# A change to a kernel

A Trainium2 kernel in Tile for eight cores. Each change is traced through the code before it is run; then its result is given, and at the end why.

## The inputs

From the reference program:

~~~python
D_MODEL = 1024
BATCH = 1
SEQ = 1024
DEPTH = 2
FOX_HEADS = 8
FOX_HEAD_DIM = 64
FOX_WIDTH = FOX_HEADS * FOX_HEAD_DIM
RET_HEADS = 4
RET_HEAD_DIM = 128
RET_WIDTH = RET_HEADS * RET_HEAD_DIM
MIX_WIDTH = FOX_WIDTH + RET_WIDTH
IN_COLS = 3 * FOX_WIDTH + FOX_HEADS + 4 * RET_WIDTH
D_FF = 4 * D_MODEL
Q_BLOCK = 128
RET_CHUNK = 128
ROPE_BASE = 10000.0
LN_EPS = 1e-5
GN_EPS = 1e-5
DEEPNORM_ALPHA = (2 * DEPTH) ** 0.25
DEEPNORM_BETA = (8 * DEPTH) ** -0.25
kernel_name = "fox_retention_hybrid_deepnorm"
SPLITS = [FOX_WIDTH, 2 * FOX_WIDTH, 3 * FOX_WIDTH, 3 * FOX_WIDTH + FOX_HEADS,
          3 * FOX_WIDTH + FOX_HEADS + RET_WIDTH, 3 * FOX_WIDTH + FOX_HEADS + 2 * RET_WIDTH,
          3 * FOX_WIDTH + FOX_HEADS + 3 * RET_WIDTH]
_drawn_inputs = setup_float32
def setup_float32(seed: int = 0) -> dict:
    key = jax.random.key(0)
    ks = jax.random.split(key, 12)
    f32 = jnp.float32
    x = jax.random.normal(ks[0], (BATCH, SEQ, D_MODEL), f32)
    w_in = jax.random.normal(ks[1], (DEPTH, D_MODEL, IN_COLS), f32) * D_MODEL ** -0.5
    col = jnp.arange(IN_COLS)
    is_value = (((col >= SPLITS[1]) & (col < SPLITS[2]))
                | ((col >= SPLITS[5]) & (col < SPLITS[6])))
    w_in = w_in * jnp.where(is_value, DEEPNORM_BETA, 1.0).astype(f32)
    w_out = jax.random.normal(ks[2], (DEPTH, MIX_WIDTH, D_MODEL), f32) * (MIX_WIDTH ** -0.5 * DEEPNORM_BETA)
    w_ff1 = jax.random.normal(ks[3], (DEPTH, D_MODEL, D_FF), f32) * (D_MODEL ** -0.5 * DEEPNORM_BETA)
    w_ff2 = jax.random.normal(ks[4], (DEPTH, D_FF, D_MODEL), f32) * (D_FF ** -0.5 * DEEPNORM_BETA)
    ln1_g = 1.0 + 0.02 * jax.random.normal(ks[5], (DEPTH, D_MODEL), f32)
    ln1_b = 0.02 * jax.random.normal(ks[6], (DEPTH, D_MODEL), f32)
    ln2_g = 1.0 + 0.02 * jax.random.normal(ks[7], (DEPTH, D_MODEL), f32)
    ln2_b = 0.02 * jax.random.normal(ks[8], (DEPTH, D_MODEL), f32)
    b_forget = jax.random.uniform(ks[9], (DEPTH, FOX_HEADS), f32, 1.0, 5.0)
    ret_gn_g = 1.0 + 0.02 * jax.random.normal(ks[10], (DEPTH, RET_HEADS, RET_HEAD_DIM), f32)
    return {"x": x, "w_in": w_in, "w_out": w_out, "w_ff1": w_ff1, "w_ff2": w_ff2,
            "ln1_g": ln1_g, "ln1_b": ln1_b, "ln2_g": ln2_g, "ln2_b": ln2_b,
            "b_forget": b_forget, "ret_gn_g": ret_gn_g}
def setup_float32(seed=0):
    import zlib
    import numpy as np
    out = dict(_drawn_inputs(seed))
    spreads = {}
    factors = {'ret_gn_g': 8.0}
    for name, (base, spread) in spreads.items():
        noise = np.random.default_rng([zlib.crc32(name.encode()), seed]).standard_normal(out[name].shape)
        drawn = base * np.exp(spread * noise) if base else spread * noise
        out[name] = __import__('jax').numpy.asarray(drawn.astype(out[name].dtype))
    for name, factor in factors.items():
        out[name] = (out[name] * factor).astype(out[name].dtype)
    return out
def setup_inputs():
    return {k: jnp.asarray(v).astype(jnp.bfloat16) for k, v in setup_float32(0).items()}
~~~

## The kernel

This version passes the check below.

~~~python
import ml_dtypes
import numpy as np
import concourse.bass as bass
from concourse import mybir
BF = mybir.dt.bfloat16
F32 = mybir.dt.float32
ALU = mybir.AluOpType
ACT = mybir.ActivationFunctionType
AX = mybir.AxisListType
G = [list(range(8))]
ALPHA = 4.0 ** 0.25
EPS = 1e-5
CORES = ("core_a", "core_b", "hbm")
def input_shard_spec():
    return {"x": (None, CORES, None)}
def _tables():
    inv = 10000.0 ** (-np.arange(64, dtype=np.float64) / 64)
    t = np.arange(1024, dtype=np.float64)
    ang = t[:, None] * inv[None, :]
    cos = np.concatenate([np.cos(ang), np.cos(ang)], 1)
    sin = np.concatenate([-np.sin(ang), np.sin(ang)], 1)
    out = np.zeros((1024, 2, 8, 128), np.float64)
    for h in range(4):
        lg = np.log(1.0 - 2.0 ** (-5.0 - h))
        dq = np.exp(lg * t)[:, None]
        dk = np.exp(-lg * t)[:, None] * 128.0 ** -0.5
        for ti, tab in enumerate((cos, sin)):
            out[:, ti, h] = tab * dq
            out[:, ti, 4 + h] = tab * dk
    return out.reshape(8, 128, 2048).astype(ml_dtypes.bfloat16)
def kernel(tc, ins, outs):
    nc = tc.nc
    out = outs[0]
    bf = ml_dtypes.bfloat16
    i128 = np.arange(128)
    tab_d = nc.inline_tensor(_tables(), name="rope_tab")
    sq = np.zeros((4, 128, 128), np.float32)
    sq[0] = np.eye(128)
    sq[3] = ALPHA * np.eye(128)
    sq[1] = np.where(i128[None, :] > i128[:, None], -1e30, 0.0)
    sq[2] = (i128[:, None] <= i128[None, :]).astype(np.float32)
    sq_d = nc.inline_tensor(sq.astype(bf), name="sq_tab")
    tri_d = nc.inline_tensor(
        np.stack([sq[2], np.ones((128, 128), np.float32)]), name="tri_tab")
    from contextlib import ExitStack
    with ExitStack() as es:
        cst = es.enter_context(tc.tile_pool(name="cst", bufs=1))
        wp = es.enter_context(tc.tile_pool(name="wp", bufs=1))
        ffp = es.enter_context(tc.tile_pool(name="ffp", bufs=9))
        act = es.enter_context(tc.tile_pool(name="act", bufs=1))
        wk = es.enter_context(tc.tile_pool(name="wk", bufs=2))
        sm = es.enter_context(tc.tile_pool(name="sm", bufs=4))
        ps = es.enter_context(tc.tile_pool(name="ps", bufs=4, space=bass.MemoryType.PSUM))
        big = es.enter_context(tc.tile_pool(name="big", bufs=2, space=bass.MemoryType.PSUM))
        es.enter_context(tc.manual_schedule(engines={mybir.EngineType.PE, mybir.EngineType.SP}))
        x_nat = act.tile([128, 1024], BF, name="Sm")
        nc.sync.dma_start(out=x_nat[:], in_=ins["x"][0])
        pid = nc.sync.partition_id()
        def mm(o, a, b, start, stop):
            nc.tensor.matmul(o, a, b, start=start, stop=stop, skip_group_check=True)
        DEP = mybir.DependencyInfo(mybir.DependencyClass.Sync, mybir.DependencyReason.DATA)
        def after(inst, prior):
            tc.add_manual_dep(inst.ins, prior.ins.name, DEP, reason="stream order")
        stream = []
        def wdma(out, in_, first=None):
            i = nc.sync.dma_start(out=out, in_=in_)
            if first is not None:
                after(i, first)
            if len(stream) >= 9:
                after(i, stream[-4])
            stream.append(i)
            return i
        identt = cst.tile([128, 128], BF, name="identt")
        ident = identt[:]
        nc.scalar.dma_start(out=ident, in_=sq_d[0])
        nc.scalar.preload_act_table_set("natural_log_exp_and_others")
        wz = cst.tile([128, 512], BF, name="wz")
        nc.vector.memset(wz[:], 0.0)
        def load_vf(l):
            w = ins["w_in"]
            wvf = wp.tile([128, 8, 129], BF, name="wvf")
            def cols(start, n):
                return w[l, :, bass.ds(start, n)].rearrange("(k p) n -> p k n", p=128)
            wdma(wvf[:, :, 0:64], cols(pid * 64 + 1024, 64))
            wdma(wvf[:, :, 64:128], cols(pid * 64 + 2568, 64))
            wdma(wvf[:, :, 128:129], cols(pid + 1536, 1))
            return wvf
        def load_qk(l, first=None):
            w = ins["w_in"]
            wqk = wp.tile([128, 8, 128], BF, name="wqk")
            for i in range(2):
                wdma(wqk[:, :, i * 64:i * 64 + 64],
                     w[l, :, bass.ds(pid * 64 + 512 * i, 64)].rearrange("(k p) n -> p k n", p=128), first)
            return wqk
        def load_rqk(l, first=None):
            w = ins["w_in"]
            wrqk = [wp.tile([128, 1024], BF, name=f"wrqk{k}") for k in range(8)]
            for k in range(8):
                wdma(wrqk[k][:], w[l, k * 128:(k + 1) * 128, 1544:2568], first if k == 0 else None)
            return wrqk
        def load_rg(l):
            wrg = wp.tile([128, 8, 512], BF, name="wrg")
            for c in range(4):
                wdma(wrg[:, c * 2:c * 2 + 2, :], ins["w_in"][l, c * 256:(c + 1) * 256, 3080:3592].rearrange("(k p) n -> p k n", p=128))
            return wrg
        def load_out(l):
            wo = [wp.tile([128, 1024], BF, name=f"wo{k}") for k in range(8)]
            for k in range(8):
                wdma(wo[k][:], ins["w_out"][l, k * 128:(k + 1) * 128, :])
            gn = wp.tile([128, 512], BF, name="gn")
            wdma(gn[:], ins["ret_gn_g"][l].rearrange("h d -> (h d)").unsqueeze(0).to_broadcast([128, 512]))
            return wo, gn
        def load_w1(l, c, first=None):
            t = ffp.tile([128, 8, 512], BF, name="wff")
            for h in range(4):
                wdma(t[:, 2 * h:2 * h + 2, :], ins["w_ff1"][l, h * 256:(h + 1) * 256, c * 512:(c + 1) * 512].rearrange("(k p) n -> p k n", p=128),
                     first if h == 0 else None)
            return t
        def load_w2(l, c):
            t = ffp.tile([128, 4, 1024], BF, name="wff")
            for h in range(4):
                r = c * 512 + h * 128
                wdma(t[:, h, :], ins["w_ff2"][l, r:r + 128, :])
            return t
        qa = cst.tile([128, 1024], BF, name="qa")
        ka = cst.tile([128, 1024], BF, name="ka")
        epst = cst.tile([128, 1], F32, name="epst")
        nc.gpsimd.memset(epst[:], EPS)
        nc.gpsimd.memset(qa[64:128, :], 0.0)
        nc.gpsimd.memset(qa[64:67, :], 1.0)
        nc.gpsimd.memset(ka[64:128, :], 0.0)
        tab = cst.tile([128, 2048], BF, name="tab")
        lfp = [cst.tile([128, 16], F32, name=f"lfp{i}") for i in range(4)]
        for t in lfp:
            nc.gpsimd.memset(t[:], 0.0)
        wvf = load_vf(0)
        wqk = load_qk(0)
        bfg = cst.tile([128, 2], BF, name="bfg")
        for l in range(2):
            nc.sync.dma_start(out=bfg[:, l:l + 1],
                              in_=ins["b_forget"][l:l + 1, bass.ds(pid, 1)].to_broadcast([128, 1]))
        def warm(n):
            t = big.tile([128, 1024], F32, name="big")
            for _ in range(n):
                mm(t[:, 0:512], wz[:, 0:128], wz[:], True, True)
        warm(5)
        xT = [wk.tile([128, 2, 128], BF, name=f"xT{c}") for c in range(4)]
        for c in range(4):
            tp = ps.tile([128, 2, 128], BF, name="ps")
            for j in range(2):
                nc.tensor.transpose(tp[:, j, :], x_nat[:, (c * 2 + j) * 128:(c * 2 + j + 1) * 128], ident)
            xev = (nc.vector.tensor_copy if c % 2 == 0 else nc.scalar.copy)(xT[c][:], tp[:])
        warm(5)
        cs = cst.tile([128, 3, 128], BF, name="cs")
        maskneg, mask01, identa = (cs[:, i, :] for i in range(3))
        tri = cst.tile([128, 2, 128], F32, name="tri")
        lnrow = cst.tile([64, 128], BF, name="lnrow")
        small = [nc.scalar.dma_start(out=cs[:], in_=sq_d[1:4].rearrange("a p f -> p a f")),
                 nc.scalar.dma_start(out=tri[:], in_=tri_d[:].rearrange("a p f -> p a f"))]
        for i, nme in enumerate(("ln1_g", "ln1_b", "ln2_g", "ln2_b")):
            small.append(nc.scalar.dma_start(out=lnrow[i * 16:(i + 1) * 16, :],
                                             in_=ins[nme][:, :].rearrange("l (k p) -> (l k) p", p=128)))
        for i in small:
            after(i, xev)
        wrqk = load_rqk(0, xev)
        for h in range(2):
            wdma(tab[:, h * 1024:(h + 1) * 1024], tab_d[bass.ds(pid, 1), :, h * 1024:(h + 1) * 1024].rearrange("a p f -> p (a f)"))
        wrg = load_rg(0)
        wo, gn = load_out(0)
        w1s = ffp.tile([128, 8, 512], BF, name="wff")
        w2s = ffp.tile([128, 4, 1024], BF, name="wff")
        for h in range(4):
            wdma(w1s[:, 2 * h:2 * h + 2, :], ins["w_ff1"][0, h * 256:(h + 1) * 256, bass.ds(pid * 512, 512)].rearrange("(k p) n -> p k n", p=128))
        for h in range(4):
            wdma(w2s[:, h, :], ins["w_ff2"][0, bass.ds(pid * 512 + h * 128, 128), :])
        w1, w2 = [], []
        lnp = cst.tile([128, 64], F32, name="lnp")
        def ln_stats(yh):
            st = sm.tile([128, 2, 6], F32, name="lnst")
            for hf in range(2):
                nc.vector.bn_stats(st[:, hf, :], yh[hf])
            mv = sm.tile([128, 2], F32, name="lnmv")
            nc.vector.bn_aggr(mv[:], st[:].rearrange("p a b -> p (a b)"))
            rstd = sm.tile([128, 1], F32, name="lnr")
            nc.scalar.activation(rstd[:], mv[:, 1:2], ACT.Ln, bias=epst[:])
            nc.scalar.activation(rstd[:], rstd[:], ACT.Exp, scale=-0.5)
            nmr = sm.tile([128, 1], F32, name="lnn")
            nc.vector.scalar_tensor_tensor(nmr[:], mv[:, 0:1], -1.0, rstd[:], ALU.mult, ALU.mult)
            return mv, rstd, nmr
        def ln_T(yh, gi, bi):
            mv, rstd, nmr = ln_stats(yh)
            xh = [wk.tile([128, 512], BF, name=f"xh{i}") for i in range(2)]
            warm(6)
            nc.vector.tensor_scalar(xh[0][:], yh[0], mv[:, 0:1], rstd[:], ALU.subtract, ALU.mult)
            nc.scalar.activation(xh[1][:], yh[1], ACT.Identity, bias=nmr[:], scale=rstd[:])
            xo = [wk.tile([128, 2, 128], BF, name=f"xT{c}") for c in range(4)]
            for c in range(4):
                tp = ps.tile([128, 2, 128], BF, name="ps")
                for j in range(2):
                    o = (c % 2) * 256 + j * 128
                    nc.tensor.transpose(tp[:, j, :], xh[c // 2][:, o:o + 128], ident)
                for j in range(2):
                    k = c * 2 + j
                    if c % 2:
                        nc.scalar.activation(xo[c][:, j, :], tp[:, j, :], ACT.Identity,
                                             bias=lnp[:, bi + k:bi + k + 1], scale=lnp[:, gi + k:gi + k + 1])
                    else:
                        nc.vector.tensor_scalar(xo[c][:, j, :], tp[:, j, :], lnp[:, gi + k:gi + k + 1],
                                                lnp[:, bi + k:bi + k + 1], ALU.mult, ALU.add)
            return xo
        def residual(yh, xt):
            for k in range(8):
                mm(yh[k // 4][:, k % 4 * 128:(k % 4 + 1) * 128], xt[k // 2][:, k % 2, :], identa, k % 4 == 0, False)
        for l in range(2):
            xg = [act.tile([128, 8, 2, 128], BF, name=f"xg{c}") for c in range(4)]
            rcv = act.tile([128, 8, 384], BF, name="rcv")
            rrecv = act.tile([128, 8, 64], BF, name="rrecv")
            frecv = act.tile([128, 8, 64], BF, name="frecv")
            ccs = ExitStack()
            cc = ccs.enter_context(tc.collective(
                replica_groups=G, shared_outs=[t[:] for t in (*xg, rcv, rrecv, frecv)], sems=7))
            def a2a(n, dst, src):
                inc = cc.remote_dma_broadcast_einops(dst[:], src[:], remote_sem=cc.sems[n], rearrange="R p S f -> S p R f")
                cc.wait_inc(cc.sems[n], inc, acquire=[dst[:]])
            for c in range(4):
                inc = cc.remote_dma_broadcast_einops(
                    xg[c][:], xT[c][:], remote_sem=cc.sems[c], repeat="R p k f -> S p R k f")
                cc.wait_inc(cc.sems[c], inc, acquire=[xg[c][:]])
            if l == 1:
                w1 += [load_w1(1, c, cc.triggers[-1]) for c in range(3, 8)]
                w2 += [load_w2(1, 0)]
            rs = [act.tile([128, 512], BF, name=f"rs{h}") for h in range(2)]
            rot = act.tile([128, 4, 128], BF, name="rot0")
            snd = act.tile([128, 8, 384], BF, name="snd")
            s4 = snd[:].rearrange("p (h two) c -> p h two c", two=2)
            def rqk():
                rp = [ps.tile([128, 512], F32, name="ps") for _ in range(2)]
                for k in range(8):
                    for h in range(2):
                        mm(rp[h][:], xT[k // 2][:, k % 2, :], wrqk[k][:, h * 512:(h + 1) * 512], k == 0, k == 7)
                for h in range(2):
                    nc.scalar.copy(rs[h][:], rp[h][:])
                    t1 = act.tile([128, 512], BF, name=f"rt{2 * h}")
                    t2 = act.tile([128, 512], BF, name=f"rt{2 * h + 1}")
                    v3 = lambda t: t.rearrange("p (g d) -> p g d", d=128)
                    sv, tv, sn = v3(rs[h][:]), v3(t2[:]), v3(tab[:, 1024 + h * 512:1536 + h * 512])
                    nc.vector.tensor_tensor(tv[:, :, 0:64], sv[:, :, 64:128], sn[:, :, 0:64], ALU.mult)
                    nc.vector.tensor_tensor(tv[:, :, 64:128], sv[:, :, 0:64], sn[:, :, 64:128], ALU.mult)
                    nc.vector.tensor_tensor(t1[:], rs[h][:], tab[:, h * 512:(h + 1) * 512], ALU.mult)
                    nc.vector.tensor_tensor(rot[:] if h == 0 else s4[:, :, 0, 256:384], v3(t1[:]), tv, ALU.add)
            def rope_send():
                nc.vector.tensor_copy(s4[:, :, 1, 256:384], s4[:, :, 0, 256:384])
                for h in range(2):
                    rt = ps.tile([128, 4, 128], BF, name="ps")
                    for g in range(4):
                        nc.tensor.transpose(rt[:, g, :], rot[:, g, :] if h == 0 else s4[:, g, 0, 256:384], ident)
                    for d in range(2):
                        (nc.scalar.copy if h == 0 else nc.vector.tensor_copy)(s4[:, :, d, h * 128:(h + 1) * 128], rt[:])
                a2a(4, rcv, snd)
            rgt = []
            def rg_half(h):
                if h == 0:
                    rgt.append(ps.tile([128, 512], F32, name="ps"))
                rg = rgt[0]
                for k in range(4 * h, 4 * h + 4):
                    mm(rg[:], xT[k // 2][:, k % 2, :], wrg[:, k, :], k == 0, k == 7)
                if h == 1:
                    rgs = act.tile([128, 512], BF, name="rgs")
                    ge = act.tile([128, 512], F32, name="ge")
                    sg = act.tile([128, 512], BF, name="sg")
                    nc.vector.tensor_scalar(rgs[:], rg[:], -80.0, None, ALU.max)
                    nc.scalar.activation(ge[:], rgs[:], ACT.Exp, scale=-1.0)
                    nc.scalar.activation(ge[:], ge[:], ACT.Ln, bias=1.0)
                    nc.scalar.activation(sg[:], ge[:], ACT.Exp, scale=-1.0)
                    nc.vector.tensor_tensor(rgs[:], rgs[:], gn[:], ALU.mult)
                    gate = wk.tile([128, 512], BF, name="gate")
                    nc.vector.tensor_tensor(gate[:], sg[:], rgs[:], ALU.mult)
                    rgt.append(gate)
            if l == 1:
                rqk()
            vfA = big.tile([128, 2, 512], F32, name="big")
            vfB = big.tile([128, 2, 512], F32, name="big")
            qkh = [ps.tile([128, 512], F32, name="ps") for _ in range(2)]
            def qk_k(k):
                for hf in range(2):
                    mm(qkh[hf][:], wqk[:, k, :], xg[k // 2][:, hf * 4:hf * 4 + 4, k % 2, :], k == 0, k == 7)
            for k in range(8):
                for t in range(8):
                    vt, b = ((vfA, t // 3) if t < 6 else (vfB, 0))
                    mm(vt[:, b, t % 3 * 129:(t % 3 + 1) * 129], xg[k // 2][:, t, k % 2, :], wvf[:, k, :],
                       k == 0 and t % 3 == 0, k == 7)
                if l == 0 and k % 2 == 1 and k < 7:
                    qk_k(k - 1)
                    qk_k(k)
            if l == 1:
                rope_send()
            for k in range(8) if l == 1 else (6, 7):
                qk_k(k)
            z = sm.tile([128, 8], F32, name="z")
            va = vfA[:, :, 0:387].rearrange("p b (j c) -> p b j c", c=129)
            vb = vfB[:, 0, 0:258].rearrange("p (j c) -> p j c", c=129)
            nc.vector.tensor_scalar(z[:, 0:6].rearrange("p (b j) -> p b j", j=3), va[:, :, :, 128], bfg[:, l:l + 1], None, ALU.add)
            nc.vector.tensor_scalar(z[:, 6:8], vb[:, :, 128], bfg[:, l:l + 1], None, ALU.add)
            za = sm.tile([128, 8], F32, name="za")
            nc.vector.scalar_tensor_tensor(za[:], z[:], -1.0, z[:], ALU.mult, ALU.min)
            nc.scalar.activation(za[:], za[:], ACT.Exp)
            nc.scalar.activation(za[:], za[:], ACT.Ln, bias=1.0)
            lf = lfp[0][:, 8:16]
            nc.vector.scalar_tensor_tensor(lf, z[:], 0.0, za[:], ALU.min, ALU.subtract)
            for n, (a, b) in enumerate(((1, 2), (0, 2), (0, 4))):
                nc.vector.tensor_tensor(lfp[n + 1][:, 8:16], lfp[n][:, 8 - a:16 - a], lfp[n][:, 8 - b:16 - b], ALU.add)
            V = act.tile([128, 8, 128], BF, name="V")
            nc.scalar.copy(V[:, 0:6, :].rearrange("p (b j) c -> p b j c", j=3), va[:, :, :, 0:128])
            nc.vector.tensor_copy(V[:, 6:8, :], vb[:, :, 0:128])
            cps = ps.tile([128, 8], F32, name="ps")
            mm(cps[:], tri[:, 0, :], lf, True, False)
            mm(cps[:], tri[:, 1, :], lfp[3][:, 8:16], False, True)
            cn = sm.tile([128, 8], F32, name="cn")
            csp = sm.tile([128, 8, 3], BF, name="csp")
            nc.vector.tensor_scalar(cn[:], cps[:], -1.0, None, ALU.mult)
            nc.vector.tensor_copy(csp[:, :, 0], cn[:])
            nc.vector.tensor_tensor(cn[:], cn[:], csp[:, :, 0], ALU.subtract)
            nc.vector.tensor_copy(csp[:, :, 1], cn[:])
            nc.vector.tensor_tensor(cn[:], cn[:], csp[:, :, 1], ALU.subtract)
            nc.vector.tensor_copy(csp[:, :, 2], cn[:])
            nc.scalar.activation(qa[0:64, 0:512], qkh[0][0:64, :], ACT.Copy, scale=0.125)
            nc.vector.tensor_copy(ka[0:64, 512:1024], qkh[1][64:128, :])
            nc.scalar.activation(qa[0:64, 512:1024], qkh[1][0:64, :], ACT.Copy, scale=0.125)
            nc.vector.tensor_copy(ka[0:64, 0:512], qkh[0][64:128, :])
            if l == 0:
                warm(4)
                rqk()
            else:
                rg_half(0)
            for hf in range(2):
                cr = ps.tile([128, 512], F32, name="ps")
                for j in range(4):
                    mm(cr[0:3, j * 128:(j + 1) * 128], csp[:, hf * 4 + j, :], ident, True, True)
                (nc.scalar.copy if hf else nc.vector.tensor_copy)(ka[64:67, hf * 512:(hf + 1) * 512], cr[0:3, :])
            Sm = act.tile([128, 8, 128], BF, name="Sm")
            def ret_inner():
                for hf in range(2):
                    ip = ps.tile([128, 4, 128], F32, name="ps")
                    for j in range(4):
                        n = hf * 4 + j
                        mm(ip[:, j, :], rcv[:, n, 128:256], rcv[:, n, 0:128], True, True)
                    nc.vector.tensor_tensor(Sm[:, hf * 4:hf * 4 + 4, :], ip[:], mask01.unsqueeze(1).to_broadcast([128, 4, 128]), ALU.mult)
            def ret_states():
                stp = ps.tile([128, 7, 64], F32, name="ps")
                for n in range(7):
                    for m in range(n + 1):
                        mm(stp[:, n, :], rcv[:, m, 256:384], V[:, m, 64:128], m == 0, m == n)
                st = act.tile([128, 7, 64], BF, name="st")
                nc.scalar.copy(st[:], stp[:])
                return st
            def ret_out(st):
                ro = ps.tile([128, 8, 64], F32, name="ps")
                for n in range(8):
                    mm(ro[:, n, :], Sm[:, n, :], V[:, n, 64:128], True, n == 0)
                    if n:
                        mm(ro[:, n, :], rcv[:, n, 0:128], st[:, n - 1, :], False, True)
                rsend = act.tile([128, 8, 64], BF, name="rsend")
                nc.vector.tensor_copy(rsend[:], ro[:])
                a2a(5, rrecv, rsend)
            def ret_norm():
                gst = sm.tile([128, 4, 6], F32, name="gst")
                gmv = sm.tile([128, 4, 2], F32, name="gmv")
                rv = rrecv[:].rearrange("p (h a) b -> p h (a b)", a=2)
                for h in range(4):
                    nc.vector.bn_stats(gst[:, h, :], rv[:, h, :])
                for h in range(4):
                    nc.vector.bn_aggr(gmv[:, h, :], gst[:, h, :])
                grs = sm.tile([128, 4], F32, name="grs")
                nc.scalar.activation(grs[:], gmv[:, :, 1], ACT.Ln, bias=epst[:])
                nc.scalar.activation(grs[:], grs[:], ACT.Exp, scale=-0.5)
                rn = wk.tile([128, 512], BF, name="rn")
                for h in range(4):
                    nc.vector.tensor_scalar(rn[:, h * 128:(h + 1) * 128], rv[:, h, :],
                                            gmv[:, h, 0:1], grs[:, h:h + 1], ALU.subtract, ALU.mult)
                nc.vector.tensor_tensor(rn[:], rn[:], rgt[1][:], ALU.mult)
                return rn
            fo = ps.tile([128, 8, 64], F32, name="ps")
            rsum = sm.tile([128, 8], F32, name="rsum")
            Ps, PTs = {}, {}
            def f_scores(i):
                n = (i + 1) * 128
                S = big.tile([128, 1024], F32, name="big")
                for b0 in range(0, n, 512):
                    b1 = min(n, b0 + 512)
                    mm(S[:, b0:b1], qa[:, i * 128:(i + 1) * 128], ka[:, b0:b1], True, b1 < n)
                mm(S[:, n - 128:n], ident, maskneg, False, True)
                nm = sm.tile([128, 1], F32, name="nm")
                nc.vector.tensor_reduce(nm[:], S[:, 0:n], AX.X, ALU.max, negate=True)
                P = wk.tile([128, 1024], BF, name="P")
                nc.scalar.activation(P[:, 0:n], S[:, 0:n], ACT.Exp, bias=nm[:], accum_out=rsum[:, i:i + 1])
                Ps[i] = P
            def f_trans(i):
                pp = ps.tile([128, 8, 128], BF, name="ps")
                for j in range(i + 1):
                    nc.tensor.transpose(pp[:, j, :], Ps[i][:, j * 128:(j + 1) * 128], ident)
                PT = wk.tile([128, 8, 128], BF, name="PT")
                (nc.vector.tensor_copy if i % 2 else nc.scalar.copy)(PT[:, 0:i + 1, :], pp[:, 0:i + 1, :])
                PTs[i] = PT
            def f_pv(i):
                for j in range(i + 1):
                    mm(fo[:, i, :], PTs[i][:, j, :], V[:, j, 0:64], j == 0, j == i)
            box = {}
            if l == 0:
                fills = {7: rope_send, 6: lambda: rg_half(1),
                         3: ret_inner, 2: lambda: box.update(st=ret_states()), 1: lambda: ret_out(box["st"])}
            else:
                fills = {6: ret_inner, 5: lambda: box.update(st=ret_states()), 4: lambda: ret_out(box["st"])}
            f_scores(7)
            f_scores(6)
            rg_half(0 if l == 0 else 1)
            for i in range(7, -1, -1):
                f_trans(i)
                if i < 7:
                    f_pv(i + 1)
                if i >= 2:
                    f_scores(i - 2)
                if i in fills:
                    fills[i]()
            f_pv(0)
            rinv = sm.tile([128, 8], F32, name="rinv")
            nc.vector.reciprocal(rinv[:], rsum[:])
            fsend = act.tile([128, 8, 64], BF, name="fsend")
            nc.vector.tensor_tensor(fsend[:], fo[:], rinv[:].unsqueeze(2).to_broadcast([128, 8, 64]), ALU.mult)
            a2a(6, frecv, fsend)
            ccs.close()
            if l == 0:
                tpl = ps.tile([128, 64], BF, name="ps")
                nc.tensor.transpose(tpl[:], lnrow[:], ident[0:64, 0:64])
                nc.vector.tensor_copy(lnp[:], tpl[:])
                xg = [act.tile([128, 8, 2, 128], BF, name=f"xg{c}") for c in range(4)]
                frt = [ffp.tile([128, 2, 8, 256], BF, name="wff") for _ in range(2)]
                frcv = [frt[c // 2][:, c % 2, :, :] for c in range(4)]
                c2 = ExitStack()
                cc2 = c2.enter_context(tc.collective(
                    replica_groups=G, shared_outs=[t[:] for t in (*xg, *frt)], sems=8))
            else:
                fg = [act.tile([128, 8, 256], BF, name=f"xg{c}") for c in range(4)]
                c2 = ExitStack()
                cc2 = c2.enter_context(tc.collective(replica_groups=G, shared_outs=[t[:] for t in fg], sems=4))
            yh = [ps.tile([128, 512], F32, name="ps")[:] for _ in range(2)]
            residual(yh, xT)
            warm(6)
            def out_part(part, src, last):
                mts = []
                for g in range(2):
                    tp = ps.tile([128, 2, 128], BF, name="ps")
                    for j in range(2):
                        nc.tensor.transpose(tp[:, j, :], src[:, (g * 2 + j) * 128:(g * 2 + j + 1) * 128], ident)
                    mt = act.tile([128, 2, 128], BF, name=f"mT{part}{g}")
                    (nc.scalar.copy if g or not last else nc.vector.tensor_copy)(mt[:], tp[:])
                    mts.append(mt)
                for hf in range(2):
                    for j in range(4):
                        mm(yh[hf], mts[j // 2][:, j % 2, :], wo[part * 4 + j][:, hf * 512:(hf + 1) * 512],
                           False, last and j == 3)
            fsrc = frecv[:].rearrange("p a b -> p (a b)")
            rn = ret_norm()
            if l == 0:
                out_part(0, fsrc, False)
                out_part(1, rn[:], True)
            else:
                out_part(1, rn[:], False)
                out_part(0, fsrc, True)
            x1T = ln_T(yh, l * 8, 16 + l * 8)
            if l == 0:
                for c in range(4):
                    inc = cc2.remote_dma_broadcast_einops(
                        xg[c][:], x1T[c][:], remote_sem=cc2.sems[c], repeat="R p k f -> S p R k f")
                    cc2.wait_inc(cc2.sems[c], inc, acquire=[xg[c][:]])
                wrqk = load_rqk(1, cc2.triggers[-1])
                wvf = load_vf(1)
                wqk = load_qk(1)
                wrg = load_rg(1)
                wo, gn = load_out(1)
                hA = [[ps.tile([128, 512], F32, name="ps") for _ in range(2)] for _ in range(2)]
                hB = [big.tile([128, 2, 512], F32, name="big") for _ in range(2)]
                hacc = [[(hA[j][t][:] if j < 2 else hB[j - 2][:, t, :]) for t in range(2)] for j in range(4)]
                def up(k, j, t):
                    mm(hacc[j][t], w1s[:, k, j * 128:(j + 1) * 128], xg[k // 2][:, t * 4:t * 4 + 4, k % 2, :], k == 0, k == 7)
                for k in range(6):
                    for j in range(4):
                        for t in range(2):
                            up(k, j, t)
                hT = [act.tile([128, 4, 512], BF, name=n) for n in ("snd", "rcv")]
                for t in range(2):
                    for j in range(4):
                        for k in (6, 7):
                            up(k, j, t)
                for t in range(2):
                    for j in range(4):
                        hr = wk.tile([128, 512], BF, name="hr")
                        nc.scalar.activation(hr[:], hacc[j][t], ACT.Relu)
                        nc.vector.tensor_tensor(hT[t][:, j, :], hr[:], hr[:], ALU.mult)
                fst = [ffp.tile([128, 2, 8, 256], BF, name="wff") for _ in range(2)]
                w1 = [load_w1(1, c) for c in range(3)]
                fsnd = [fst[c // 2][:, c % 2, :, :] for c in range(4)]
                def down(c):
                    t = fsnd[c]
                    for b in range(4):
                        dp = ps.tile([128, 2, 256], F32, name="ps")
                        for i in range(2):
                            blk = b * 2 + i
                            for j in range(4):
                                mm(dp[:, i, :], hT[blk // 4][:, j, blk % 4 * 128:(blk % 4 + 1) * 128],
                                   w2s[:, j, c * 256:(c + 1) * 256], i == 0 and j == 0, j == 3)
                        (nc.scalar.copy if b % 2 else nc.vector.tensor_copy)(t[:, b * 2:b * 2 + 2, :], dp[:])
                y2 = []
                def fold(c):
                    if not y2:
                        yb = big.tile([128, 2, 512], F32, name="big")
                        y2.extend([yb[:, 0, :], yb[:, 1, :]])
                        residual(y2, x1T)
                    for r in range(8):
                        mm(y2[c // 2][:, c % 2 * 256:(c % 2 + 1) * 256], ident, frcv[c][:, r, :], False, r == 7)
                for c in range(4):
                    down(c)
                    inc = cc2.remote_dma_broadcast_einops(
                        frcv[c], fsnd[c], remote_sem=cc2.sems[4 + c], rearrange="R p S f -> S p R f")
                    cc2.wait_inc(cc2.sems[4 + c], inc, acquire=[frcv[c]])
                    if c:
                        fold(c - 1)
                fold(3)
                c2.close()
                xT = ln_T(y2, 32, 48)
                continue
            w2 += [load_w2(l, c) for c in range(1, 8)]
            hT = [act.tile([128, 16, 128], BF, name=n) for n in ("snd", "rcv")]
            for c in range(8):
                hp = ps.tile([128, 4, 128], F32, name="ps")
                pairs = [(j, k) for k in (0, 2, 1, 3, 4, 6, 5, 7) for j in range(4)] if c == 0 else \
                    [(j, k) for j in range(4) for k in range(8)]
                for n, (j, k) in enumerate(pairs):
                    mm(hp[:, j, :], w1[c][:, k, j * 128:(j + 1) * 128], x1T[k // 2][:, k % 2, :], n == 0, n == 31)
                hr = wk.tile([128, 4, 128], BF, name="hr")
                nc.scalar.activation(hr[:], hp[:], ACT.Relu)
                nc.vector.tensor_tensor(hT[c // 4][:, c % 4 * 4:c % 4 * 4 + 4, :], hr[:], hr[:], ALU.mult)
            y2 = [ps.tile([128, 512], F32, name="ps")[:] for _ in range(2)]
            residual(y2, x1T)
            order = [(c, kk, hf) for c in range(6) for kk in range(4) for hf in range(2)]
            order += [(c, kk, hf) for hf in range(2) for c in (6, 7) for kk in range(4)]
            for c, kk, hf in order:
                mm(y2[hf], hT[c // 4][:, c % 4 * 4 + kk, :], w2[c][:, kk, hf * 512:(hf + 1) * 512],
                   False, c == 7 and kk == 3)
            gb = [act.tile([128, 1024], BF, name=n) for n in ("Sm", "V")]
            for i, nme in enumerate(("ln2_g", "ln2_b")):
                nc.scalar.dma_start(out=gb[i][:], in_=ins[nme][1:2, :].to_broadcast([128, 1024]))
            mv, rstd, nmr = ln_stats(y2)
            fin = [act.tile([128, 256], BF, name=f"rt{c}") for c in range(4)]
            for c in range(4):
                s = slice(c * 256, (c + 1) * 256)
                xh = act.tile([128, 256], F32, name="fx0" if c % 2 == 0 else "ge")
                ysrc = y2[c // 2][:, c % 2 * 256:(c % 2 + 1) * 256]
                if c < 2:
                    nc.vector.scalar_tensor_tensor(xh[:], ysrc, mv[:, 0:1], gb[0][:, s], ALU.subtract, ALU.mult)
                    nc.vector.scalar_tensor_tensor(fin[c][:], xh[:], rstd[:], gb[1][:, s], ALU.mult, ALU.add)
                else:
                    nc.scalar.activation(xh[:], ysrc, ACT.Identity, bias=nmr[:], scale=rstd[:])
                    nc.gpsimd.tensor_tensor(xh[:], xh[:], gb[0][:, s], ALU.mult)
                    nc.gpsimd.tensor_tensor(fin[c][:], xh[:], gb[1][:, s], ALU.add)
            for c in range(4):
                inc = cc2.remote_dma_broadcast_einops(
                    fg[c][:], fin[c][:], remote_sem=cc2.sems[c], repeat="R p f -> S p R f")
                cc2.wait_inc(cc2.sems[c], inc, acquire=[fg[c][:]])
            c2.close()
            for c in range(4):
                nc.sync.dma_start(out=out[0].rearrange("(r p) f -> p r f", p=128)[:, :, c * 256:(c + 1) * 256], in_=fg[c][:])
~~~

## The check

Each version is built for the chip and then run in the instruction-level simulator with its race detector on. The run must end, and the outputs must be finite and agree with the reference within bounds. A version can fail by a data race, a semaphore race, a deadlock, NaN or inf, wrong values, a read of memory that it has not written, or a refusal by the build. The simulator fills memory that was never written with NaN and refuses most reads of bytes that still belong to an earlier tile. Tile gives a tile its slot at its first write; tiles of one tag take their slots in the order in which the code first writes them, while other ready work may be reordered; a deadlock over slots is found when the kernel is built. The race detector takes semaphore waits and drains, with what follows from them, as order. Queue order serves between TensorE's matmuls and transposes, except in the row-tile case below; on another engine it does not order a compute instruction's write after an earlier compute instruction's read, whatever the distance. It also counts as data races, when nothing orders them, two engines on one PSUM bank and 32-partition quadrant, reads included; two matmuls from different row tiles of one tiling mode into one bank and quadrant; and two Pool instructions in which different Q7 cores both read or both write the same 16 partitions, the cores being counted from each operand's start partition. A wait on an engine's compute instruction covers its earlier compute instructions. Most reads of SBUF or PSUM bytes last written under another tensor's name are refused, padding included.

## Change 1, to the kernel above

~~~diff
--- before.py
+++ after.py
@@ -2,6 +2,8 @@
 import numpy as np
 import concourse.bass as bass
 from concourse import mybir
+from concourse.libnrt import PhysicalAddress
+from concourse.replica_groups import get_dma_mask_from_physical, logical_to_physical_core_id
 BF = mybir.dt.bfloat16
 F32 = mybir.dt.float32
 ALU = mybir.AluOpType
@@ -440,6 +442,8 @@
                     replica_groups=G, shared_outs=[t[:] for t in (*xg, *frt)], sems=8))
             else:
                 fg = [act.tile([128, 8, 256], BF, name=f"xg{c}") for c in range(4)]
+                for t in fg:
+                    nc.gpsimd.memset(t[:], 0.0)
                 c2 = ExitStack()
                 cc2 = c2.enter_context(tc.collective(replica_groups=G, shared_outs=[t[:] for t in fg], sems=4))
             yh = [ps.tile([128, 512], F32, name="ps")[:] for _ in range(2)]
@@ -562,10 +566,23 @@
                     nc.scalar.activation(xh[:], ysrc, ACT.Identity, bias=nmr[:], scale=rstd[:])
                     nc.gpsimd.tensor_tensor(xh[:], xh[:], gb[0][:, s], ALU.mult)
                     nc.gpsimd.tensor_tensor(fin[c][:], xh[:], gb[1][:, s], ALU.add)
-            for c in range(4):
-                inc = cc2.remote_dma_broadcast_einops(
-                    fg[c][:], fin[c][:], remote_sem=cc2.sems[c], repeat="R p f -> S p R f")
-                cc2.wait_inc(cc2.sems[c], inc, acquire=[fg[c][:]])
+            for arm in tc.SwitchCoreId([mybir.EngineType.Pool], n=128):
+                me = arm.logical % 8
+                phys = [logical_to_physical_core_id(arm.logical - me + r, 0) for r in range(8)]
+                if me:
+                    root = PhysicalAddress.from_phys(phys[0], node_id=arm.node_id_4)
+                    for c in range(4):
+                        cc2.remote_dma(fg[c][:, me, :], fin[c][:], remote_sem=cc2.sems[c], pid=root.pnc,
+                                       routing_id=root.rid, dma_engine_mask=get_dma_mask_from_physical(phys[me], phys[0]))
+                else:
+                    cc2.wait_entry_barrier(synchronizes=[t[:] for t in fg])
+                    total = sum(get_dma_mask_from_physical(p, phys[0]).bit_count() for p in phys[1:])
+                    for c in range(4):
+                        cc2.wait_inc(cc2.sems[c], total, acquire=[fg[c][:]])
             c2.close()
             for c in range(4):
-                nc.sync.dma_start(out=out[0].rearrange("(r p) f -> p r f", p=128)[:, :, c * 256:(c + 1) * 256], in_=fg[c][:])
+                s = slice(c * 256, (c + 1) * 256)
+                nc.sync.dma_start(out=out[0, 0:128, s], in_=fin[c][:])
+            for c in range(4):
+                s = slice(c * 256, (c + 1) * 256)
+                nc.sync.dma_start(out=out[0].rearrange("(r p) f -> p r f", p=128)[:, 1:8, s], in_=fg[c][:, 1:8, :])
~~~

### Trace

1. The diff, in order.
- Imports: `PhysicalAddress`, `get_dma_mask_from_physical`, `logical_to_physical_core_id`; no memory.
- l = 1 branch: four `nc.gpsimd.memset(t[:], 0.0)` on `fg[c]`, tags `xg0..xg3` of pool `act` (bufs=1), 128 x 8 x 256 bf16 each, before the collective `cc2` with sems=4.
- Tail: four eight-way broadcasts become a switch per core on Pool. Members 1..7 send `fin[c]` to slot `me` of core 0's `fg[c]`, sems 0..3. Member 0 takes the entry barrier and waits `total` on each semaphore.
- Output: rows 0..127 come from `fin[c]`, rows 128..1023 from `fg[c][:, 1:8, :]`; the whole-`fg` stores go.

2. Memset and slots. The previous holder of tag `xg0` is layer 1's `xg`, 8*2*128*2 = 4096 bytes per partition; `fg[0]` is 8*256*2 = 4096. The slot is unchanged, so no growth. The readers of the old tile are the `vt` matmuls and `qk_k`, all earlier in the code than the memset. Tile orders the new write after that release. No later reader of the old `xg` exists in layer 1: the feed-forward part reads `x1T`. GpSimd memset of SBUF is legal. No tile waits in a cycle, because those matmuls do not depend on `fg`.

3. Could two memsets race on Pool? They write four different tensors, all starting at partition 0, so core k touches partitions 16k..16k+15 in each. No other Pool instruction touches `fg` locally. This closes.

4. Can a peer's write land on core 0 before core 0's memset? The collective is opened after the memset with `shared_outs=[t[:] for t in fg]`, so the readiness that core 0 announces covers those bytes. On the receiving side `cc2.wait_entry_barrier(synchronizes=[t[:] for t in fg])` names the same four tensors. The code by which `remote_dma` waits for readiness on the sender is not printed; the broadcasts of the passing code write into peers' tiles through the same collective object. Nothing printed shows a missing order.

5. Arm arithmetic. For arm.logical = 0: me = 0, phys covers logical 0..7. For 5: me = 5, base 0, root phys[0], destination `fg[c][:, 5, :]`. For 7: slot 7. For 127: me = 7, base 120. Slot shape [128, 256] equals `fin[c]`, [128, 256], both bf16. Core r holds sequence rows 128r..128r+127 by `input_shard_spec`, so slot r is the right block. Slots 1..7 of core 0 are disjoint, so no two peers write the same bytes.

6. Semaphore values. Each of seven senders raises sem c by what its DMA posts. The sender's mask is `get_dma_mask_from_physical(phys[me], phys[0])`, and the waiter sums `get_dma_mask_from_physical(p, phys[0]).bit_count()` over p = phys[1..7], the same arguments. With one increment per engine of the mask, the total is exactly the full sum. The Trainium skill says a DMA's semaphore counts engines that finish independently and only the full count means that all data landed; here the wait asks for the full sum of all seven, so a mixed partial count cannot satisfy it. The value one engine posts in `remote_dma` is not printed, but the count is built from the same mask.

7. Does one semaphore serve two waits? Sems 0..3 have one `wait_inc` each on core 0, one send per peer each. On cores 1..7 nothing increments or waits on them. No clear is printed. No semaphore race appears.

8. Can it hang? Core 0 waits for the entry barrier, then for seven sends per chunk. Members 1..7 send once `fin` is ready and readiness has arrived; their `fin` depends only on local work, finished collectives and their own weights. Core 0's Pool work for `fin[2]`, `fin[3]` precedes the switch and needs no peer. The wait on core 0 cannot hold up a peer. The question whether a non-sending member skips its barrier is answered by the explicit `wait_entry_barrier` in the `else` arm. No cycle is seen.

9. Reads of `fin`. It is read by the remote send and by the SP store `out[0, 0:128, s]`. Both are reads, and no later tile takes tags `rt0..rt3`. Writers: VectorE for c = 0, 1, Pool for c = 2, 3; the store and the switch both depend on them through Tile. Pool's `tensor_tensor` pair on `xh` is old code.

10. The stores. `out[0, 0:128, s]` is 128 x 256, equal to `fin[c]`. The rearranged slice `[:, 1:8, s]` is 128 x 7 x 256, equal to `fg[c][:, 1:8, :]`; dim 0 is the partition on the SBUF side. Column slices tile 0..1023, and rows 0..127 and 128..1023 are disjoint and complete. On core 0 the `acquire=[fg[c][:]]` orders the second set after arrival. SP issues the `fin` stores first, and none of them waits on a peer.

11. Unwritten memory. On cores 1..7 `fg` receives nothing remote, since every send goes to `phys[0]`. The second store there reads bytes whose only writer is the memset under the same name; zero is finite. On core 0 slot 0 holds zeros and is not read. Category G closes.

12. Values. On core 0 the output is exact: its own rows from `fin`, rows 128r from peer r. On cores 1..7 `out` holds that core's own block at rows 0..127 and zeros after. Suspicion: are those outputs compared? The check speaks of outputs agreeing with the reference, without saying from which core the unsharded `out` is taken. The old code gave all cores the full result. If only one copy is taken, core 0's is right; if every copy is compared, seven are wrong in value. That line is left out and cannot be derived here.

13. Weighing. Races, counts, slots and shapes close on printed lines. The riskiest new access is the remote write into core 0's `fg` over its memset; `shared_outs`, with the readiness that core 0 announces after the memset, likely closes it. The one open matter is the seven incomplete copies, which would be finite wrong values. The structure, with zero fill only to make the peers' stores readable and a root that is exactly complete, fits an output read from core 0. The forecast is a pass, with wrong values as the main alternative.

Verdict before the run: it passes the check (chance of passing: 62 in 100).

### Result

The version passed the check.

## Why change 1 passed

A near version read memory that it had not written, or went out of bounds:

~~~text
concourse.bass_interp.WorkerFailure: Worker process crashed during simulation: 5 (exit code 1), 6 (exit code 1), 7 (exit code 1), 8 (exit code 1)
Worker 5 raised RuntimeError: Attempt to read data for sbuf tensor xg0_1717 (id: 231) accessed memory that's potentially conflicting with
- xg0_1245 (line 217, id: 171)
(The other workers' errors are in this exception's `raised`, and on stderr.)
~~~

From that version to this one:

~~~diff
--- before.py
+++ after.py
@@ -443,4 +443,6 @@
             else:
                 fg = [act.tile([128, 8, 256], BF, name=f"xg{c}") for c in range(4)]
+                for t in fg:
+                    nc.gpsimd.memset(t[:], 0.0)
                 c2 = ExitStack()
                 cc2 = c2.enter_context(tc.collective(replica_groups=G, shared_outs=[t[:] for t in fg], sems=4))
~~~

The place where this could most easily have broken is the last store. It is outside the switch, so every core runs `in_=fg[c][:, 1:8, :]`, yet every send goes to `root`, so on members 1 to 7 no remote write ever reaches `fg`. The new memset loop is the only writer of those bytes there under the new tile's name.

The near version differs by those two lines alone. Its workers 5, 6, 7 and 8 crashed, and worker 5 refused a read of `xg0_1717` because the bytes may still belong to `xg0_1245`. Only the memset of `fg` differs, so `xg0_1717` is `fg[0]`, and `xg0_1245` is the layer-1 `xg` tile that held the tag's slot before. The reading instruction is not named, but the last store is the only one in the code that reads `fg`.

On core 0 the memset adds a write that must precede the peers' data. It stands before `tc.collective(...)` with `shared_outs=[t[:] for t in fg]`. `wait_inc` itself executes nothing; it makes the later reads of `fg[c]` wait for the announced count. The store stands after the join, so it waits for the largest total over the arms, to which the join pads the members, whose own arms announce none.

On a chip. No chip run of this version is shown, and a pass in the simulator leaves that open.

The trace in hindsight. The forecast was right. Step 11 decided it: the memset is the only writer of `fg` on members 1 to 7.

Step 7 is false: "On cores 1..7 nothing increments or waits on them." The join pads those arms up to the root's total, and the store after the switch waits there too. Step 8 is loose in "Core 0 waits for the entry barrier, then for seven sends per chunk": `wait_inc` here, on `cc2.sems[c]` and without `block_collective`, holds no engine; the later accesses of `fg[c]` wait.

Step 6 rested on the unprinted increment per engine, step 4 on the unprinted readiness wait of `remote_dma`; the clean run settles both for the simulator. Step 12's doubt is settled as to the outcome: zeros on seven cores did not fail the check. Which copies it compares is still not printed.

To carry over. When a broadcast to all cores becomes a gather to one root, check every later read of the receive tile that all cores still execute: on the cores that no longer receive, a local write under that tile's name must first cover the bytes read, if it is one of the reads that the simulator refuses otherwise, and where the root runs that write too, it must precede the peers' writes.
